# Decoder step: three-bank rotation for the query/key transposes, and a re-staggered prompt-attention pipeline that starts the page-key transposes and a retention token tile earlier

A Trainium2 kernel in raw Bass, reviewed for correctness before it was run.

## The reference

~~~python
import math
import jax, jax.numpy as jnp
from jax import lax
import numpy as np
D_MODEL = 1024
BATCH = 1
SEQ = 512
DEPTH = 2
DEC_BATCH = 8
DEC_SEQ = 4
PAST_LEN = 1024
PAGE_SIZE = 128
R_HEADS = 4
R_DK = 128
R_DV = 256
R_CHUNK = 128
R_QK = R_HEADS * R_DK
R_V = R_HEADS * R_DV
M_HEADS = 8
M_DH = 64
M_W = M_HEADS * M_DH
M_BLOCK = 256
M_TOPK = 3
M_QBLOCK = 128
ROPE_THETA = 10000.0
D_FF = -(-8 * D_MODEL // (3 * 256)) * 256
IN_WIDTH = 2 * R_QK + 2 * R_V + 3 * M_W + 2 * D_MODEL
NORM_EPS = 1e-6
kernel_name = "hybrid_retention_moba_decoder_step"
def rms_norm(x, g):
    xf = x.astype(jnp.float32)
    y = xf * lax.rsqrt(jnp.mean(xf * xf, axis=-1, keepdims=True) + NORM_EPS)
    return (y * g.astype(jnp.float32)).astype(x.dtype)
def head_rms(o):
    return o * lax.rsqrt(jnp.mean(o * o, axis=-1, keepdims=True) + NORM_EPS)
def split_proj(proj):
    widths = (R_QK, R_QK, R_V, R_V, M_W, M_W, M_W, D_MODEL, D_MODEL)
    out, start = [], 0
    for w in widths:
        out.append(proj[..., start:start + w])
        start += w
    return out
def retnet_rotate(x, pos):
    angle = 1.0 / (10000.0 ** jnp.linspace(0.0, 1.0, R_DK // 2, dtype=jnp.float32))
    ang = jnp.repeat(pos.astype(jnp.float32)[:, None] * angle[None, :], 2, axis=-1)[:, None, :]
    xf = x.astype(jnp.float32)
    rot = jnp.stack((-xf[..., 1::2], xf[..., ::2]), axis=-1).reshape(xf.shape)
    return (xf * jnp.cos(ang) + rot * jnp.sin(ang)).astype(x.dtype)
def rope(x, pos):
    half = M_DH // 2
    inv = ROPE_THETA ** (-jnp.arange(half, dtype=jnp.float32) / half)
    ang = pos.astype(jnp.float32)[:, None] * inv[None, :]
    cos, sin = jnp.cos(ang)[:, None, :], jnp.sin(ang)[:, None, :]
    xf = x.astype(jnp.float32)
    x1, x2 = xf[..., :half], xf[..., half:]
    return jnp.concatenate([x1 * cos - x2 * sin, x2 * cos + x1 * sin], axis=-1).astype(x.dtype)
def retention_chunk(q, k, v, s_prev, log_gamma):
    L = q.shape[1]
    n = jnp.arange(L, dtype=jnp.float32)
    diff = n[:, None] - n[None, :]
    decay = jnp.where(diff >= 0, jnp.exp(log_gamma[:, None, None] * jnp.maximum(diff, 0.0)), 0.0)
    qf, kf, vf = q.astype(jnp.float32), k.astype(jnp.float32), v.astype(jnp.float32)
    inner = jnp.einsum('bihd,bjhd->bhij', qf, kf) * decay[None]
    o = jnp.einsum('bhij,bjhv->bihv', inner, vf)
    q_decay = jnp.exp(log_gamma[None, :] * (n[:, None] + 1.0))
    o = o + jnp.einsum('bihd,bhdv->bihv', qf * q_decay[None, :, :, None], s_prev)
    k_decay = jnp.exp(log_gamma[None, :] * (L - 1.0 - n[:, None]))
    s_new = (jnp.exp(log_gamma * L)[None, :, None, None] * s_prev
             + jnp.einsum('bjhd,bjhv->bhdv', kf * k_decay[None, :, :, None], vf))
    return o, s_new
def retention_prompt(q, k, v, log_gamma):
    B, S = q.shape[:2]
    nc = S // R_CHUNK
    def to_chunks(t):
        return t.reshape((B, nc, R_CHUNK) + t.shape[2:]).swapaxes(0, 1)
    def step(s, xs):
        qc, kc, vc = xs
        o, s = retention_chunk(qc, kc, vc, s, log_gamma)
        return s, o
    s0 = jnp.zeros((B, R_HEADS, R_DK, R_DV), jnp.float32)
    s_fin, o = lax.scan(step, s0, (to_chunks(q), to_chunks(k), to_chunks(v)))
    return o.swapaxes(0, 1).reshape(B, S, R_HEADS, R_DV), s_fin
def moba_select(q, means, n_full, k_sel):
    s = jnp.einsum('hqd,hnd->hqn', q.astype(jnp.float32), means.astype(jnp.float32))
    cand = jnp.arange(means.shape[1])[None, None, :] < n_full[None, :, None]
    s = jnp.where(cand, s, -jnp.inf)
    _, idx = lax.top_k(s, k_sel)
    valid = idx < n_full[None, :, None]
    return idx, valid
def moba_core(q, kg, vg, valid, k_own, v_own, own_mask):
    qf = q.astype(jnp.float32) * (M_DH ** -0.5)
    s_own = jnp.einsum('hqd,hkd->hqk', qf, k_own.astype(jnp.float32))
    s_own = jnp.where(own_mask[None], s_own, -jnp.inf)
    if kg is None:
        p = jax.nn.softmax(s_own, axis=-1)
        return jnp.einsum('hqk,hkd->hqd', p, v_own.astype(jnp.float32))
    H, Q, ks, blk = kg.shape[:4]
    s_past = jnp.einsum('hqd,hqnkd->hqnk', qf, kg.astype(jnp.float32))
    s_past = jnp.where(valid[..., None], s_past, -jnp.inf).reshape(H, Q, ks * blk)
    p = jax.nn.softmax(jnp.concatenate([s_past, s_own], axis=-1), axis=-1)
    p_past = p[..., :ks * blk].reshape(H, Q, ks, blk)
    p_own = p[..., ks * blk:]
    return (jnp.einsum('hqnk,hqnkd->hqd', p_past, vg.astype(jnp.float32))
            + jnp.einsum('hqk,hkd->hqd', p_own, v_own.astype(jnp.float32)))
def moba_prompt(q, k, v):
    B, S = q.shape[:2]
    nb_pad = -(-S // M_BLOCK)
    pad = nb_pad * M_BLOCK - S
    kp = jnp.pad(k, ((0, 0), (0, pad), (0, 0), (0, 0)))
    vp = jnp.pad(v, ((0, 0), (0, pad), (0, 0), (0, 0)))
    kb = kp.reshape(B, nb_pad, M_BLOCK, M_HEADS, M_DH).transpose(0, 3, 1, 2, 4)
    vb = vp.reshape(B, nb_pad, M_BLOCK, M_HEADS, M_DH).transpose(0, 3, 1, 2, 4)
    n_cand = (S - 1) // M_BLOCK
    k_sel = min(M_TOPK, n_cand)
    means = jnp.mean(kb[:, :, :n_cand].astype(jnp.float32), axis=3) if k_sel > 0 else None
    qh = q.transpose(0, 2, 1, 3)
    nq = S // M_QBLOCK
    def one(n):
        b = n // nq
        q0 = (n % nq) * M_QBLOCK
        q_blk = lax.dynamic_slice(qh, (b, 0, q0, 0), (1, M_HEADS, M_QBLOCK, M_DH))[0]
        kb_b = lax.dynamic_index_in_dim(kb, b, 0, keepdims=False)
        vb_b = lax.dynamic_index_in_dim(vb, b, 0, keepdims=False)
        pos = q0 + jnp.arange(M_QBLOCK)
        own = q0 // M_BLOCK
        k_own = lax.dynamic_index_in_dim(kb_b, own, 1, keepdims=False)
        v_own = lax.dynamic_index_in_dim(vb_b, own, 1, keepdims=False)
        own_mask = (own * M_BLOCK + jnp.arange(M_BLOCK))[None, :] <= pos[:, None]
        if k_sel > 0:
            m_b = lax.dynamic_index_in_dim(means, b, 0, keepdims=False)
            idx, valid = moba_select(q_blk, m_b, pos // M_BLOCK, k_sel)
            kg = jax.vmap(lambda t, i: t[i])(kb_b, idx)
            vg = jax.vmap(lambda t, i: t[i])(vb_b, idx)
        else:
            kg = vg = valid = None
        return moba_core(q_blk, kg, vg, valid, k_own, v_own, own_mask)
    out = lax.map(one, jnp.arange(B * nq))
    out = out.reshape(B, nq, M_HEADS, M_QBLOCK, M_DH).transpose(0, 1, 3, 2, 4).reshape(B, S, M_W)
    return out.astype(q.dtype)
def moba_sample(q, k_new, v_new, k_pages, v_pages, page_table):
    DB, L = q.shape[:2]
    n_pages = page_table.shape[1]
    past_len = n_pages * PAGE_SIZE
    ppb = M_BLOCK // PAGE_SIZE
    n_full = past_len // M_BLOCK
    k_sel = min(M_TOPK, n_full)
    tail_page0 = n_full * ppb
    tail_len = past_len - n_full * M_BLOCK
    pos = past_len + jnp.arange(L)
    own_pos = n_full * M_BLOCK + jnp.arange(tail_len + L)
    own_mask = own_pos[None, :] <= pos[:, None]
    n_full_q = pos // M_BLOCK
    hidx = jnp.arange(M_HEADS)[:, None, None, None]
    def one(q_b, kn_b, vn_b, pt_b):
        qh = q_b.swapaxes(0, 1)
        k_tail = k_pages[pt_b[tail_page0:]].reshape(tail_len, M_HEADS, M_DH)
        v_tail = v_pages[pt_b[tail_page0:]].reshape(tail_len, M_HEADS, M_DH)
        k_own = jnp.concatenate([k_tail.astype(jnp.float32), kn_b.astype(jnp.float32)], 0).swapaxes(0, 1)
        v_own = jnp.concatenate([v_tail.astype(jnp.float32), vn_b.astype(jnp.float32)], 0).swapaxes(0, 1)
        if k_sel > 0:
            k_full = k_pages[pt_b[:n_full * ppb]].reshape(n_full, M_BLOCK, M_HEADS, M_DH)
            means = jnp.mean(k_full.astype(jnp.float32), axis=1).swapaxes(0, 1)
            idx, valid = moba_select(qh, means, n_full_q, k_sel)
            phys = pt_b[idx[..., None] * ppb + jnp.arange(ppb)]
            kg = k_pages[phys, :, hidx].reshape(M_HEADS, L, k_sel, M_BLOCK, M_DH)
            vg = v_pages[phys, :, hidx].reshape(M_HEADS, L, k_sel, M_BLOCK, M_DH)
        else:
            kg = vg = valid = None
        return moba_core(qh, kg, vg, valid, k_own, v_own, own_mask)
    out = jax.vmap(one)(q, k_new, v_new, page_table)
    return out.swapaxes(1, 2).reshape(DB, L, M_W).astype(q.dtype)
def forward(x, pos, ret_mix, attn_mix, g_mix, w_in, w_br_ret, w_br_att, w_out, g_ffn, w_gu, w_down, g_final):
    B, L = x.shape[:2]
    states = []
    for l in range(DEPTH):
        h = rms_norm(x, g_mix[l])
        proj = jnp.einsum('bld,de->ble', h, w_in[l])
        rq, rk, rv, rg, mq, mk, mv, gate_r, gate_a = split_proj(proj)
        rq = retnet_rotate(rq.reshape(B, L, R_HEADS, R_DK), pos)
        rk = retnet_rotate(rk.reshape(B, L, R_HEADS, R_DK), pos) * (R_DK ** -0.5)
        rv = rv.reshape(B, L, R_HEADS, R_DV)
        ro, r_state = ret_mix(l, rq, rk, rv)
        ro = (head_rms(ro).reshape(B, L, R_V) * jax.nn.silu(rg.astype(jnp.float32))).astype(x.dtype)
        mq = rope(mq.reshape(B, L, M_HEADS, M_DH), pos)
        mk = rope(mk.reshape(B, L, M_HEADS, M_DH), pos)
        mv = mv.reshape(B, L, M_HEADS, M_DH)
        mo = attn_mix(l, mq, mk, mv)
        merged = (jax.nn.sigmoid(gate_r) * (ro @ w_br_ret[l])
                  + jax.nn.sigmoid(gate_a) * (mo @ w_br_att[l]))
        x = x + merged @ w_out[l]
        h2 = rms_norm(x, g_ffn[l])
        gu = h2 @ w_gu[l]
        x = x + (jax.nn.silu(gu[..., :D_FF]) * gu[..., D_FF:]) @ w_down[l]
        states.append((mk, mv, r_state))
    return rms_norm(x, g_final), states
def setup_inputs(seed: int = 0) -> dict:
    key = jax.random.key(seed)
    ks = jax.random.split(key, 18)
    f32 = jnp.float32
    n_pages = PAST_LEN // PAGE_SIZE
    n_pool = (DEC_BATCH * n_pages * 5) // 4
    def nrm(k, shape, scale):
        return jax.random.normal(k, shape, f32) * scale
    perm = jax.random.permutation(ks[5], n_pool)[: DEC_BATCH * n_pages]
    return {
        "x_prompt": nrm(ks[0], (BATCH, SEQ, D_MODEL), 1.0),
        "x_sample": nrm(ks[1], (DEC_BATCH, DEC_SEQ, D_MODEL), 1.0),
        "cache_k": nrm(ks[2], (DEPTH, n_pool, PAGE_SIZE, M_HEADS, M_DH), 1.0),
        "cache_v": nrm(ks[3], (DEPTH, n_pool, PAGE_SIZE, M_HEADS, M_DH), 1.0),
        "state_ret": nrm(ks[4], (DEPTH, DEC_BATCH, R_HEADS, R_DK, R_DV), 1.0),
        "page_table": perm.reshape(DEC_BATCH, n_pages).astype(jnp.int32),
        "g_mix": 1.0 + nrm(ks[6], (DEPTH, D_MODEL), 0.02),
        "w_in": nrm(ks[7], (DEPTH, D_MODEL, IN_WIDTH), D_MODEL ** -0.5),
        "w_br_ret": nrm(ks[8], (DEPTH, R_V, D_MODEL), R_V ** -0.5),
        "w_br_att": nrm(ks[9], (DEPTH, M_W, D_MODEL), M_W ** -0.5),
        "w_out": nrm(ks[10], (DEPTH, D_MODEL, D_MODEL), D_MODEL ** -0.5),
        "g_ffn": 1.0 + nrm(ks[11], (DEPTH, D_MODEL), 0.02),
        "w_gu": nrm(ks[12], (DEPTH, D_MODEL, 2 * D_FF), D_MODEL ** -0.5),
        "w_down": nrm(ks[13], (DEPTH, D_FF, D_MODEL), D_FF ** -0.5),
        "g_final": 1.0 + nrm(ks[14], (D_MODEL,), 0.02),
    }
def reference(x_prompt, x_sample, cache_k, cache_v, state_ret, page_table,
              g_mix, w_in, w_br_ret, w_br_att, w_out, g_ffn, w_gu, w_down, g_final):
    weights = (g_mix, w_in, w_br_ret, w_br_att, w_out, g_ffn, w_gu, w_down, g_final)
    log_gamma = jnp.log1p(-jnp.exp2(-5.0 - jnp.arange(R_HEADS, dtype=jnp.float32)))
    pos_p = jnp.arange(x_prompt.shape[1])
    def ret_prompt(l, q, k, v):
        return retention_prompt(q, k, v, log_gamma)
    def att_prompt(l, q, k, v):
        return moba_prompt(q, k, v)
    y_prompt, st_p = forward(x_prompt, pos_p, ret_prompt, att_prompt, *weights)
    past_len = page_table.shape[1] * PAGE_SIZE
    pos_s = past_len + jnp.arange(x_sample.shape[1])
    def ret_sample(l, q, k, v):
        return retention_chunk(q, k, v, state_ret[l].astype(jnp.float32), log_gamma)
    def att_sample(l, q, k, v):
        return moba_sample(q, k, v, cache_k[l], cache_v[l], page_table)
    y_sample, st_s = forward(x_sample, pos_s, ret_sample, att_sample, *weights)
    k_prompt = jnp.stack([s[0] for s in st_p])
    v_prompt = jnp.stack([s[1] for s in st_p])
    state_ret_prompt = jnp.stack([s[2] for s in st_p]).astype(state_ret.dtype)
    k_sample = jnp.stack([s[0] for s in st_s])
    v_sample = jnp.stack([s[1] for s in st_s])
    state_ret_sample = jnp.stack([s[2] for s in st_s]).astype(state_ret.dtype)
    return (y_prompt, y_sample, k_prompt, v_prompt, state_ret_prompt, k_sample, v_sample, state_ret_sample)
_drawn_inputs = setup_inputs
def setup_inputs(seed=0):
    import zlib
    import numpy as np
    out = dict(_drawn_inputs(seed))
    spreads = {}
    factors = {'g_ffn': 2.758, 'g_final': 2.861}
    for name, (base, spread) in spreads.items():
        noise = np.random.default_rng([zlib.crc32(name.encode()), seed]).standard_normal(out[name].shape)
        drawn = base * np.exp(spread * noise) if base else spread * noise
        out[name] = __import__('jax').numpy.asarray(drawn.astype(out[name].dtype))
    for name, factor in factors.items():
        out[name] = (out[name] * factor).astype(out[name].dtype)
    return out
~~~

## The kernel before

This version passed the check below.

Parts that the change does not touch are left out, as marked.

~~~python
from contextlib import ExitStack, contextmanager
import numpy as np
import concourse.bass as bass
from concourse import mybir
F32 = mybir.dt.float32
F32R = mybir.dt.float32r
I32 = mybir.dt.int32
ALU = mybir.AluOpType
ACT = mybir.ActivationFunctionType
AX = mybir.AxisListType.X
P = 128
D_MODEL, SEQ, DEPTH = 1024, 512, 2
DEC_B, DEC_L, PAST, PAGE = 8, 4, 1024, 128
R_HEADS, R_DK, R_DV = 4, 128, 256
M_HEADS, M_DH, M_BLOCK = 8, 64, 256
D_FF = 2816
EPS = 1e-6
NS = DEC_B * DEC_L
N = SEQ + NS
HALF = N // 2
KT = D_MODEL // P
FT = D_FF // P
TT = SEQ // P + 1
ROWS = [P] * (TT - 1) + [NS]
ORDER = (TT - 1,) + tuple(range(TT - 1))
ORDERS = {"mqk": tuple(range(TT - 2)) + (TT - 1, TT - 2), "rqk": (0, 1, TT - 1) + tuple(range(2, TT - 1))}
KG = P // NS
def row_tile(name, f):
    return f // TT, (ORDERS.get(name, ORDER) if f < TT else ORDER)[f % TT]
UC = 256
N_PAGES = PAST // PAGE
GRP = 4
NG = DEC_B // GRP
V_STEP = NG * N_PAGES
BIG = 1e30
M_SCALE = M_DH ** -0.5
LOG_G = np.log1p(-np.exp2(-5.0 - np.arange(R_HEADS, dtype=np.float32))).astype(np.float32)
G_CHUNK = [float(x) for x in np.exp(LOG_G * np.float32(P))]
G_STEP = [float(x) for x in np.exp(LOG_G * np.float32(DEC_L))]
NC = 6
CHUNK = 8
NQ = FT // CHUNK * CHUNK
NF = FT - NQ
CUT = [CHUNK * (c + 1) for c in range(NQ // CHUNK)]
# ... lines 45 to 51 left out
STEPS = seven_steps()
NSU = len(STEPS)
STEP_OF = {f: s for s, (kind, f, _) in enumerate(STEPS) if kind == "g"}
PHASES = [("mqk", 4, 20), ("mv", 2, 10), ("rqk", 4, 20), ("rv", 4, 20), ("br_att", 8, 16), ("rg", 4, 8),
# ... lines 56 to 60 left out
NU, NT = _u, _t - 1
NX = 4 * KT + NF
# ... lines 63 to 65 left out
NSIG, NVAL = 3 * KT + FT, 2 * KT + NC + NSU
NPAIR = NQ // 2
HK = KT // 2
C_MQ, C_MV, C_RQ, C_RV, C_RG, C_GR, C_GA = 3072, 4096, 0, 1024, 2048, 4608, 5632
CA_PARTS = [("dect", 4 * P), ("qdt", 4 * P), ("cosr", TT * 64), ("sinr", TT * 64), ("cosm", TT * 32),
# ... lines 71 to 76 left out
NCA = _c
def shape_constants():
# ... lines 79 to 106 left out
    put("seqm", np.tile(b[:, None] == np.arange(DEC_B)[None], (R_HEADS, 1)))
# ... lines 108 to 115 left out
class Order:
# ... lines 117 to 121 left out
    def wait(self):
        self.eng.wait_ge(self.sem, self.base + self.n)
    def hold(self):
        hold(self.eng, self.sem, self.base + self.n)
# ... lines 126 to 133 left out
IDLE = []
# ... lines 135 to 143 left out
def build(nc, x_prompt, x_sample, cache_k, cache_v, state_ret, page_table, g_mix, w_in, w_br_ret, w_br_att,
# ... lines 145 to 154 left out
    def sem(name):
        return ctx.enter_context(nc.semaphore(name))
    XT = at("XT", [P, KT, N])
    G1 = at("G1", [P, KT, N], F32, 16512)
    XN = XT[:, :, SEQ:N]
    MVP, KSO, RKP, RVP = XT[:, 0, 0:SEQ], XT[0:NS, 1, 0:SEQ], XT[:, 2, 0:SEQ], XT[:, 3:5, 0:SEQ]
    XTD = nc.dram_tensor("x_kept", [P, KT, N], F32)
    XHOFF = top[0]
    XH, XL = at("XH", [P, KT, N], F32R), at("XL", [P, KT, N], F32R)
    RAW = at("RAW", [P, 2, 8 * UC])
    WHOFF = top[0]
    WH, WL = at("WH", [P, 2, 8 * UC], F32R), at("WL", [P, 2, 8 * UC], F32R)
    FIX = at("FIX", [P, 2 * P])
    IDENT, ONES = FIX[:, 0:P], FIX[:, P:2 * P]
    STK = at("STK", [P, NS])[:]
    GT = at("GT", [P, 40])
    TOP_RSTDB = top[0]
    RSTDB = at("RSTDB", [P, N])
    EAOFF = top[0]
    assert EAOFF == TOP_RSTDB + 4 * N
    EA = at("EA", [P, 2, N])
    EB = at("EB", [P, 2, N])
    SM = at("SM", [P, 96])
    RT, RTK, VAR = SM[:, 0:5], SM[:, 5:10], SM[:, 10:15]
    NM, RSUM, RINV = SM[:, 20:24], SM[:, 36:40], SM[:, 92:96]
    SSQ, RMS, RRS = SM[:, 24:28], SM[:, 28:32], SM[:, 32:36]
    BS, BM, PEN, BIAS, EQ = SM[:, 40:44], SM[:, 44:49], SM[:, 50:54], SM[:, 54:59], SM[:, 60:64]
    SUM0 = SM[:, 40:45]
    T1A, ES, SRI, MHALF = SM[:, 64:66], SM[:, 68:73], SM[:, 74:76], SM[:, 80:85]
    PTAB = at("PTAB", [1, DEC_B * N_PAGES], I32)
    XS = EA[:, 0, 0:512].rearrange("p (a c) -> p a c", a=2)
    RO1, RO2 = EA[:, 1, 0:256], EA[:, 1, 256:512]
    DIAG = EA[:].rearrange("p a n -> p (a n)")[:, 0:TT * P].rearrange("p (t c) -> p t c", t=TT)
# ... lines 188 to 190 left out
    KQ = at("KQ", [P, 4, 7, 2, HALF], F32R, R0)
    K2, K3 = row_at(14), row_at(21)
    XP = at("XP", [P, KT, N], F32, row_at(28))
    VB = at("VB", [P, 6, HALF], F32, row_at(40))
    FIN0, FIN1 = at("FIN0", [P, 1, 2, N], F32R, row_at(43)), at("FIN1", [P, NF - 1, 2, N], F32R, R0)
    HIDDEN_HI = [FIN0[:, 0, 0, :]] + [FIN1[:, k, 0, :] for k in range(NF - 1)]
    HIDDEN_LO = [FIN0[:, 0, 1, :]] + [FIN1[:, k, 1, :] for k in range(NF - 1)]
    def quadrant_pair(name, off):
        return (at(f"{name}H", [P, HK, HALF], F32R, off), at(f"{name}L", [P, HK, HALF], F32R, off + 4 * HK * HALF))
    QUAD = 8 * HK * HALF
# ... lines 201 to 203 left out
    XF = at("XF", [P, KT, N], F32, row_at(28))
    SF = [at(f"SF{i}", [P, HK, HALF], F32, K2 + 4 * N + 4 * HK * HALF * i) for i in range(2)]
    CH = at("CH", [P, 16, 512], F32R, WHOFF)
# ... lines 207 to 211 left out
    XTF = nc.dram_tensor("x_parked", [P, KT, N], F32)
    CL = at("CL", [P, NCA], F32, R0)
    R1 = R0 + NCA * 4 + 32 & ~31
    MOH, MOL = at("MOH", [P, 4, N], F32R, R1), at("MOL", [P, 4, N], F32R, R1 + 16 * N)
    GREG = R1 + 32 * N
    RK = at("RK", [P, TT - 1, 512], F32, GREG)
    RKS = at("RKS", [P, P], F32, GREG + 8192)
    RV = at("RV", [P, TT - 1, 1024], F32, GREG + TT * 2048)
    RVS = at("RVS", [P, 256], F32, GREG + TT * 2048 + 16384)
    RQ = at("RQ", [P, TT, 512], F32, GREG + TT * 6144)
    ROT = at("ROT", [P, KT, N], F32, GREG + TT * 6144)
    MH, ML = at("MH", [P, KT, N], F32R, GREG + TT * 6144), at("ML", [P, KT, N], F32R, GREG)
    ROREG = GREG + TT * 6144 + 4 * KT * N
    RTT = at("RTT", [P, KT, N], F32, ROREG)
    ROH, ROL = at("ROH", [P, KT, N], F32R, ROREG), at("ROL", [P, KT, N], F32R, R1)
    QM = at("QM", [P, 4, 256], F32, GREG)
    KM = at("KM", [P, DEC_B, P], F32, GREG + 4096)
    S0 = at("S0", [P, 4, 4, 256], F32, GREG + TT * 2048)
    ST = at("ST", [P, 4, 256], F32, ROREG + 4 * KT * N)
    SGATE = at("SGATE", [P, KT, NS], F32, ROREG + 4 * KT * N + 4096)
    MT = at("MT", [P, 8, SEQ], F32, GREG)
    QK = at("QK", [P, TT, 1024], F32, GREG + 20480)
    PR = at("PR", [P, 3, 2, 512], F32, GREG + 20480)
    PT = at("PT", [P, 2, 2, 512], F32, GREG + 32768)
    KTT = [at(f"KTT{i}", [P, GRP, 4, P], F32, GREG + TT * 2048 + i * 8192) for i in range(2)]
    PG = at("PG", [P, 2, GRP, 512], F32, GREG + 40960)
    PGE = at("PGE", [P, GRP, 512], F32, EAOFF)
    MV = at("MV", [P, TT - 1, 512], F32, GREG + 57344)
    SP_ = [at(f"SP_{g}", [P, PAST + NS], F32, GREG + 57344 + g * 4608) for g in range(NG)]
    PTS = [at(f"PTS{g}", [P, 9, P], F32, GREG + 57344 + g * 4608) for g in range(NG)]
    OS = at("OS", [P, 512], F32, GREG + 66560)
    MVS = at("MVS", [P, 512], F32, GREG + 68608)
    OWNK = at("OWNK", [P, 4, NS], F32, GREG + 70656)
    QB = at("QB", [P, 4, 256], F32, EAOFF + 8 * N)
    XIN = at("XIN", [P, TT, D_MODEL], F32, GREG)
    GIN = at("GIN", [40, P], F32, GREG + TT * 4096)
    XSQ = at("XSQ", [P, TT, D_MODEL], F32, GREG + TT * 4096 + 512)
    YO = at("YO", [P, TT, D_MODEL], F32, GREG)
    GD = at("GD", [P, KT, P], F32, EAOFF)
    PS = ctx.enter_context(nc.psum_tensor("PS", [P, 8, 512], F32))
# ... lines 252 to 255 left out
    IND, QD = CL[:, a:a + 512], CL[:, a + 512:a + 1024]
# ... lines 257 to 325 left out
    def diag(t, row):
        a = t[:, 0, 0:4]
        return bass.AP(a.tensor, a.offset + 0, [list(a.ap[0]), [256, 4], [36, 8], [1, 4]])
    def own_query(hp, z):
        return QB[64 * z:64 * z + 64, hp, :].rearrange("p (b c) -> p b c", c=32)[:, :, 8 * hp + 4 * z:8 * hp + 4 * z + 4]
    def page_slot(r):
        if r < V_STEP:
            used = [r % 2 == q % 2 for q in range(r)]
            return r % 2, PG[:, r % 2], sum(used), V_STEP // 2 + len(range(r % 2, V_STEP, 3))
        slot, before = (r - V_STEP) % 3, (r - V_STEP) // 3
        keys = V_STEP // 2 if slot < 2 else 0
        buf = PG[:, slot] if slot < 2 else PGE[:]
        return slot, buf, keys + before, keys + len(range(slot, V_STEP, 3))
    def row_bank(name, f):
        if name == "rqk" and f < 2:
            return 1, slice(f * UC, (f + 1) * UC)
        return (3, 6)[f % 2], slice(0, UC)
    X_PIECES = (slice(0, 256), slice(256, 512), slice(512, D_MODEL))
    def first_bank(f):
        return {4: 5, 5: 7}.get(f, f % 4)
    def out_pair(t):
        return (0, 2, 6, 4, 0)[t]
    def value_tiles(g, p):
        step, out = g * N_PAGES + p, []
        for r in ((0, 1) if step == 0 else (step + 1,) if step + 1 < 4 * (TT - 1) else ()):
            u, i = divmod(r, TT - 1)
            out += [u * TT, u * TT + 1] if i == 0 else [u * TT + 1 + i]
        return out
# ... lines 354 to 357 left out
    def pages(eng, lay, seqs, arrived, between=None):
        for r in range(4 * N_PAGES):
# ... lines 360 to 362 left out
            for b in seqs:
                if r >= V_STEP + 3:
                    hold(eng, pvs_page, lay * 64 + 4 * (r - V_STEP - 3) + b + 1)
                elif r >= V_STEP + 2:
                    hold(eng, sc_done, lay * 18 + 18)
                    hold(eng, rot_free, lay * 40 + 42)
# ... lines 369 to 466 left out
    def _(pool):
# ... lines 468 to 477 left out
        for lay in range(DEPTH):
            pool.memset(QB[:], 0.0).then_inc(qb_zero, 1)
            hold(pool, rot_free, lay * 40 + 22)
            pool.dma_start(k_prompt[bass.ds(lay, 1)].rearrange("o b (t p) h d -> p (o b t) (h d)", p=P),
                           QK[:, 0:TT - 1, 512:1024]).then_inc(kp_out, 16)
            hold(pool, tile_free, lay * NT + T0["rqk"] + 2)
            pool.dma_start(v_prompt[bass.ds(lay, 1)].rearrange("o b (t p) h d -> p (o b t) (h d)", p=P),
# ... lines 485 to 534 left out
    def _(pe):
        def square_sums(count, bank=4):
            pe.wait_ge(sq_added, 8 * count)
            for t in range(TT - 1):
# ... lines 539 to 542 left out
            last.then_inc(nsum, 1)
        def spread(count, banks):
            pe.wait_ge(ndiag, count)
            for t in range(TT - 1):
# ... lines 547 to 572 left out
        for lay in range(DEPTH):
            def split_ready(u):
                pe.wait_ge(lo_ready, lay * NU + u + 1 + 2)
            def sample_part(u, bank, parts):
                raw = RAW[:, u % 2, :].rearrange("p (k c) -> p k c", c=UC)
                pe.wait_ge(xn_ready, lay + 1)
# ... lines 579 to 614 left out
            def first_tile(f):
# ... lines 616 to 631 left out
                last.then_inc(tile_done, 1)
            def token_part(name, f, ks):
                u, t = row_tile(name, f)
                n = ROWS[t]
# ... lines 636 to 651 left out
            def feature_tile(tile, pair, slot, cols, c0, kts, rhs, first=True, final=True, part=None,
# ... lines 653 to 658 left out
                for i, k in enumerate(kts):
                    if part is not None and k not in part:
                        continue
                    for a, w, x in ((0, wh, hi), (1, wh, lo), (2, wl, hi)):
                        for h in range(2):
                            block = x[k] if isinstance(x, list) else x[:, k, :]
                            last = pe.matmul(PS[:, 2 * pair + h, 0:HALF], w[:, i, c0:c0 + P],
                                             block[:, h * HALF:(h + 1) * HALF],
                                             start=first and i == 0 and a == 0,
                                             stop=final and i == len(kts) - 1 and a == 2)
                if final:
                    last.then_inc(tile_done, 1)
# ... lines 671 to 676 left out
                feature_tile(tile + 1, 2 * slot + 1, slot, UC, P, kk, rhs, final=False, part=kk[:6])
                pe.wait_ge(x_lo, x_at)
                feature_tile(tile, 2 * slot, slot, UC, 0, kk, rhs, first=False, part=kk[6:])
                feature_tile(tile + 1, 2 * slot + 1, slot, UC, P, kk, rhs, first=False, part=kk[6:])
            def unit2(u, slot, tile, kts, rhs):
                split_ready(u)
                feature_tile(tile, 2 * slot, slot, UC, 0, kts, rhs)
                feature_tile(tile + 1, 2 * slot + 1, slot, UC, P, kts, rhs)
            def transposes(srcs, base, pairs, between):
                for j, src in enumerate(srcs):
                    if j >= 2:
                        done = tr_act if j % 2 == 0 else tr_dve
                        pe.wait_ge(done, lay * 8 + base // 2 + j // 2)
                    for t, n in enumerate(ROWS):
                        bank = pairs[j % 2][t == TT - 1]
                        if t < TT - 1:
                            pe.transpose(PS[:, bank, t * P:(t + 1) * P], src(t), IDENT)
                        else:
                            pe.matmul(PS[:, bank, 0:NS], src(t), STK, start=True, stop=True).then_inc(tr_done, 1)
                    between(j)
                if base:
                    to_columns(1)
                pe.wait_ge(tr_act, lay * 8 + base // 2 + 4)
                pe.wait_ge(tr_dve, lay * 8 + base // 2 + 4)
            first_tiles()
            for f in range(3, 6 * TT):
                first_tile(f)
            pe.wait_ge(rot_free, lay * 40 + 22)
            def rows_of(a, j):
                return lambda t: a[:, t, j * P:(j + 1) * P]
            def key_rows(h):
                return lambda t: RK[:, t, h * P:(h + 1) * P] if t < TT - 1 else RKP[:, h * P:(h + 1) * P]
            def sample_kv(j):
                if j == 3:
                    pe.wait_ge(tile_free, lay * NT + T0["rqk"] + 2)
                    pe.matmul(PS[0:NS, 0, :], STK, QK[:, TT - 1, 512:1024], start=True, stop=True).then_inc(own_done, 1)
                if j == 7:
                    pe.matmul(PS[0:NS, 1, :], STK, MVP, start=True, stop=True).then_inc(own_done, 1)
            def sample_rkv(j):
                if j == 3:
                    for h in range(R_HEADS):
                        pe.matmul(PS[NS * h:NS * h + NS, 0, 0:P], STK, RKP[:, h * P:(h + 1) * P], start=True, stop=True)
                    for h in range(R_HEADS):
                        last = pe.matmul(PS[NS * h:NS * h + NS, 1, 0:UC], STK, RVP[:, h // 2, h % 2 * UC:(h % 2 + 1) * UC],
                                         start=True, stop=True)
                    last.then_inc(rs_done, 1)
            transposes([rows_of(QK, j) for j in range(8)], 0, ((4, 5), (6, 7)), sample_kv)
            def scores(s):
                hp, t = divmod(s, 4)
                if s >= 2:
                    pe.wait_ge(s_exp, lay * 16 + s - 1)
                for z in range(2):
                    r = slice(64 * z, 64 * z + 64)
                    last = pe.matmul(PS[:, 2 + 2 * (s % 2) + z, 0:(t + 1) * P], MT[r, hp, t * P:(t + 1) * P],
                                     MT[r, 4 + hp, 0:(t + 1) * P], start=True, stop=True)
                last.then_inc(s_done, 1)
            def turn_probs(s):
                t = s % 4
                pe.wait_ge(s_prob, lay * 16 + s + 1)
                if s == 0:
                    pe.wait_ge(rt_taken, 2 * lay + 1)
                if s:
                    pe.wait_ge(pt_evac, lay * 16 + s)
                for z in range(2):
                    for kt in range(t + 1):
                        last = pe.transpose(PS[:, 6 + z, kt * P:(kt + 1) * P],
                                            PR[:, s % 3, z, kt * P:(kt + 1) * P], IDENT)
                last.then_inc(pt_done, 1)
            def attend(s):
                hp, t = divmod(s, 4)
                pe.wait_ge(pt_evac, lay * 16 + s + 1)
                if t == 0 and hp >= 2:
                    pe.wait_ge(mo_lo, lay * 4 + hp - 1)
                elif t == 0 and hp == 0:
                    pe.wait_ge(own_act, lay * 2 + 1)
                elif t == 0:
                    pe.wait_ge(tile_free, lay * NT + T0["rqk"] + 4)
                for kt in range(t + 1):
                    for z in range(2):
                        last = pe.matmul(PS[64 * z:64 * z + 64, hp % 2, t * P:(t + 1) * P],
                                         MV[:, kt, (2 * hp + z) * 64:(2 * hp + z + 1) * 64],
                                         PT[:, s % 2, z, kt * P:(kt + 1) * P], start=kt == 0, stop=kt == t)
                if t == 3:
                    last.then_inc(pv_done, 1)
            scores(0)
            scores(1)
            spread(2 * lay + 1, (6, 7))
            pe.wait_ge(own_act, lay * 2 + 2)
            token_part("rqk", 0, kk)
            for s in range(16):
                if s + 2 < 16:
                    scores(s + 2)
                if s == 3:
                    token_part("rqk", 1, kk[6:])
                if s >= 2:
                    attend(s - 2)
                if s == 1:
                    pe.wait_ge(tile_free, lay * NT + T0["rqk"] + 3)
                    token_part("rqk", 1, kk[:3])
                if s == 2:
                    token_part("rqk", 1, kk[3:6])
                turn_probs(s)
            attend(14)
            token_part("rqk", 2, kk)
            attend(15)
            def turn_keys(q, seqs):
                r = q
                slot, buf, before, per = page_slot(r)
                if seqs[0] == 0:
                    pe.wait_ge(page_in[slot], (lay * per + before + 1) * 32)
                else:
                    pe.wait_ge(page_in_b[slot], (lay * per + before + 1) * 32)
                for b in seqs:
                    c = 4 * q + b
                    if c >= 3:
                        pe.wait_ge(kt_act, lay * 64 + c - 2)
                    elif c:
                        pe.wait_ge(mo_lo, lay * 4 + 2 + c)
                    for hp in range(4):
                        last = pe.transpose(PS[:, (c + 2) % 3, hp * P:(hp + 1) * P],
                                            buf[:, b, hp * P:(hp + 1) * P], IDENT)
                    last.then_inc(kt_done, 1)
            def key_scores(q):
                g, p = q // 8, q % 8
                pe.wait_ge(kt_act, lay * 64 + 4 * q + 4)
                if q == N_PAGES:
                    pe.wait_ge(e_done, lay * 2 + 1)
                for hp in range(4):
                    for b in range(GRP):
                        last = pe.matmul(PS[32 * b:32 * b + 32, 4 + p // 4, (p % 4) * P:(p % 4 + 1) * P],
                                         QB[:, hp, (g * GRP + b) * 32:(g * GRP + b + 1) * 32],
                                         KTT[q % 2][:, b, hp, :], start=hp == 0, stop=hp == 3)
                last.then_inc(sc_done, 1)
                if p == N_PAGES - 1:
                    for hp in range(4):
                        for b in range(GRP):
                            last = pe.matmul(PS[32 * b:32 * b + 32, 7, g * NS:(g + 1) * NS],
                                             QB[:, hp, (g * GRP + b) * 32:(g * GRP + b + 1) * 32],
                                             OWNK[:, hp, :], start=hp == 0, stop=hp == 3)
                    last.then_inc(sc_done, 1)
            turn_keys(0, (0, 1))
            turn_keys(0, (2, 3))
            for q in range(NG * N_PAGES):
                if q == N_PAGES:
                    for f in range(N_PAGES + 3, N_PAGES + 5):
                        token_part("rqk", f, kk)
                if q + 1 < NG * N_PAGES:
                    turn_keys(q + 1, (0, 1))
                if q + 1 < NG * N_PAGES:
                    token_part("rqk", filler(q), kk[:4])
                    turn_keys(q + 1, (2, 3))
                    token_part("rqk", filler(q), kk[4:])
                key_scores(q)
            def turn_sample_probs(g):
# ... lines 831 to 1001 left out
            def seven(s):
# ... lines 1003 to 1012 left out
                def moving(q, k, low):
                    if kind == "g":
                        return (Q11, QS1, QS2, Q12, QS3, QS4, Q22)[q][low][:, k, :]
                    return KQ[:, k, (0, 3, 4, 1, 5, 6, 2)[q], low, :]
                def product(n, w, bank, start=False):
                    if s == 0:
                        pe.wait_ge(q_lo, lay * 7 + n)
# ... lines 1020 to 1076 left out
    def _(act):
        def x_parts(m, gcol, ready, squared):
            hold(act, *ready)
            hold(act, sq_added, squared)
            act.activation(EB[:, 0, :], XT[:, m, :], ACT.Square).then_inc(sq_ready, 1)
            act.activation(XH[:, m, :], XT[:, m, :], ACT.Copy, scale=GT[:, gcol]).then_inc(hi_val, 1)
        act.dma_start(GIN[0:16, :], g_mix.rearrange("l (m p) -> (l m) p", p=P)).then_inc(g_in, 16)
        act.dma_start(GIN[16:32, :], g_ffn.rearrange("l (m p) -> (l m) p", p=P)).then_inc(g_in, 16)
# ... lines 1085 to 1101 left out
        for lay in range(DEPTH):
# ... lines 1103 to 1107 left out
            def ahead(name, i, j, per, n=8 * UC):
                split(2 * i + (U0[name] + j + 1), (j + 1) % 2, n,
                      (tile_done, lay * NT + T0[name] + per * j + i * (2 * per)))
            def done(tile):
                act.wait_ge(tile_done, lay * NT + tile + 1)
            def value_tile(name, f, dst, bank):
                u, t = row_tile(name, f)
                act.wait_ge(tile_done, lay * NT + T0[name] + f + 1)
                act.activation(dst[:, u * UC:(u + 1) * UC], PS[:, bank, 0:UC],
                               ACT.Copy, scale=RT[:, t:t + 1]).then_inc(tile_free, 1)
            def to_rotate(f):
                u, t = row_tile("rqk", f)
                act.wait_ge(tile_done, lay * NT + T0["rqk"] + f + 1)
                act.wait_ge(rot_free, lay * 40 + 20 + f + 1)
                bank, cols = row_bank("rqk", f)
                act.activation(XS[:, f % 2, :], PS[:, bank, cols], ACT.Copy,
                               scale=(RT if u < 2 else RTK)[:, t:t + 1]).then_inc(tile_free, 1)
            for u in range(4):
                ahead("mqk", u // 2, u % 2, TT)
                if u == 0:
                    act.wait_ge(rt_ready, lay + 1)
                for f in range(u * TT, (u + 1) * TT):
                    t = row_tile("mqk", f)[1]
                    done(T0["mqk"] + f)
                    act.wait_ge(rot_free, lay * 40 + f + 1)
                    act.activation(XS[:, f % 2, :], PS[:, first_bank(f), 0:UC], ACT.Copy,
                                   scale=RT[:, t:t + 1]).then_inc(tile_free, 1)
            act.wait_ge(xt_kept, lay * 16 + 16)
            for j in range(2):
                ahead("mv", 0, j, TT)
                for f in range(j * TT, (j + 1) * TT):
                    t = row_tile("mv", f)[1]
                    value_tile("mv", f, MV[:, t, :] if t < TT - 1 else MVP, first_bank(4 * TT + f))
            act.wait_ge(qb_zero, lay + 1)
            for j in range(0, 8, 2):
                act.wait_ge(tr_done, lay * 16 + j + 1)
                act.activation(MT[:, j, :], PS[:, 4, :], ACT.Copy, scale=-M_SCALE if j < 4 else 1.0)
                if j < 4:
                    for z in range(2):
                        last = act.activation(own_query(j, z), PS[64 * z:64 * z + 64, 5, 0:NS]
                                              .rearrange("p (b q) -> p b q", q=DEC_L), ACT.Copy)
                else:
                    last = act.activation(OWNK[:, j - 4, :], PS[:, 5, 0:NS], ACT.Copy)
                last.then_inc(tr_act, 1)
            def exp(s):
                w = (s % 4 + 1) * P
                act.wait_ge(s_max, lay * 16 + s + 1)
                if s >= 3:
                    act.wait_ge(pt_done, lay * 16 + s - 2)
                for z in range(2):
                    c = 2 * (s % 2) + z
                    last = act.activation(PR[:, s % 3, z, 0:w], PS[:, 2 + c, 0:w], ACT.Exp, bias=NM[:, c:c + 1],
                                          scale=-1.0, accum_out=RSUM[:, c:c + 1])
                last.then_inc(s_exp, 1)
            for j, dst in enumerate((KSO, MVS[0:NS, :])):
                act.wait_ge(own_done, lay * 2 + j + 1)
                act.activation(dst, PS[0:NS, j, :], ACT.Copy).then_inc(own_act, 1)
            act.wait_ge(kp_out, lay * 16 + 16)
            def attended(hp):
                act.wait_ge(pv_done, lay * 4 + hp + 1)
                act.activation(MOH[:, hp, 0:SEQ], PS[:, hp % 2, :], ACT.Copy).then_inc(mo_hi, 1)
            exp(0)
            for s in range(16):
                hp, t = divmod(s, 4)
                if s + 1 < 16:
                    exp(s + 1)
                if s == 0:
                    to_rotate(0)
                act.wait_ge(pt_done, lay * 16 + s + 1)
                act.activation(PT[:, s % 2, :, 0:(t + 1) * P], PS[:, 6:8, 0:(t + 1) * P], ACT.Copy).then_inc(pt_evac, 1)
                if t == 1 and hp:
                    attended(hp - 1)
                if s == 4:
                    to_rotate(1)
            attended(3)
            def exp_group(g):
                act.wait_ge(sel_ready, lay * 2 + g + 1)
                if g == 0:
                    act.wait_ge(kv_out, lay * 48 + 48)
                for k in range(4):
                    act.activation(SP_[g][:, k * 256:(k + 1) * 256],
                                   PS[:, 4 + k // 2, (k % 2) * 256:(k % 2 + 1) * 256],
                                   ACT.Exp, bias=BIAS[:, k:k + 1], scale=M_SCALE, accum_out=ES[:, k:k + 1])
                act.activation(SP_[g][:, PAST:PAST + NS], PS[:, 7, g * NS:(g + 1) * NS], ACT.Exp,
                               bias=BIAS[:, 4:5], scale=M_SCALE, accum_out=ES[:, 4:5]).then_inc(e_done, 1)
            def keys_turned(q, seqs):
                for b in seqs:
# ... lines 1195 to 1199 left out
            def split_at(name, j):
                v = U0[name] + j
                split(v, j % 2, 8 * UC, (tile_done, lay * NT + T0["rqk"] + (v - 1 - U0["rqk"]) * TT))
            def sample_probs_turned(g):
                act.wait_ge(pts_done, lay * 2 + g + 1)
# ... lines 1205 to 1231 left out
            def sample_value(f):
                h = f // TT
                act.wait_ge(tile_done, lay * NT + T0["rv"] + f + 1)
                act.activation(RVP[:, h // 2, h % 2 * UC:(h % 2 + 1) * UC], PS[:, row_bank("rv", f)[0], 0:UC],
                               ACT.Copy, scale=RT[:, TT - 1:TT]).then_inc(tile_free, 1)
            def value(f):
                t = row_tile("rv", f)[1]
# ... lines 1239 to 1256 left out
            for j in range(0, 8, 2):
                act.wait_ge(tr_done, lay * 16 + 8 + j + 1)
                act.activation(RTT[:, j, 0:SEQ], PS[:, 6, :], ACT.Copy)
                act.activation(RTT[:, j, SEQ:N], PS[:, 7, 0:NS], ACT.Copy).then_inc(tr_act, 1)
                if j == 4:
                    act.wait_ge(rs_done, lay + 1)
# ... lines 1263 to 1304 left out
            act.wait_ge(rms_ready, lay * 5 + 5)
            act.activation(QM[:, 0, :], PS[:, 5, 0:256], ACT.Copy, scale=RRS[:, 0:1]).then_inc(o_scaled, 1)
            ahead("br_ret", 0, 0, 2)
            act.wait_ge(ot_done, lay * 5 + 5)
# ... lines 1309 to 1464 left out
        for t, n in enumerate(ROWS):
            act.wait_ge(tr_done, DEPTH * 16 + t + 1)
            act.activation(YO[0:n, t, 0:512], PS[0:n, out_pair(t), :], ACT.Copy,
                           scale=RT[0:n, t:t + 1]).then_inc(y_act, 1)
    @block.vector
    def _(dve):
# ... lines 1471 to 1474 left out
        RB = halves(RSTDB[:])
        def variance(count, bank=4):
            dve.wait_ge(nsum, count)
            dve.tensor_scalar(VAR, PS[:, bank, 0:TT], 1.0 / D_MODEL, EPS, ALU.mult, ALU.add).then_inc(nvar, 1)
        def spread_rt(count):
            dve.wait_ge(nrt, count)
# ... lines 1481 to 1518 left out
        for lay in range(DEPTH):
# ... lines 1520 to 1530 left out
            def ahead(name, i, j, n=8 * UC):
                split(2 * i + (U0[name] + j + 1), (j + 1) % 2, n)
            def rotate(src, dst, cos, sin, n, heads, pairs, before):
                s = pairs(src)
                w = s[0].shape[-1]
# ... lines 1536 to 1560 left out
            for u in range(4):
# ... lines 1562 to 1564 left out
                for f in range(u * TT, (u + 1) * TT):
                    t = row_tile("mqk", f)[1]
                    dve.wait_ge(tile_free, lay * NT + T0["mqk"] + f + 3)
                    rotate(XS[:, f % 2, :], QK[:, t, u * UC:(u + 1) * UC], cl("cosm")[:, t * 32:(t + 1) * 32],
                           cl("sinm")[:, t * 32:(t + 1) * 32], P, 4, rope_pairs, lay * 40 + f + 2)
            for j in range(2):
                ahead("mv", 0, j)
            dve.wait_ge(rot_free, lay * 40 + 22)
            spread_rt(2 * lay + 1)
            dve.wait_ge(qb_zero, lay + 1)
            for j in range(1, 8, 2):
                dve.wait_ge(tr_done, lay * 16 + j + 1)
                if j < 4:
                    dve.tensor_scalar(MT[:, j, :], PS[:, 6, :], -M_SCALE, None, ALU.mult)
                    for z in range(2):
                        last = dve.tensor_copy(own_query(j, z), PS[64 * z:64 * z + 64, 7, 0:NS]
                                               .rearrange("p (b q) -> p b q", q=DEC_L))
                else:
                    dve.tensor_copy(MT[:, j, :], PS[:, 6, :])
                    last = dve.tensor_copy(OWNK[:, j - 4, :], PS[:, 7, 0:NS])
                last.then_inc(tr_dve, 1)
            def row_max(s):
                t, b = s % 4, s % 2
                dve.wait_ge(s_done, lay * 16 + s + 1)
                d = PS[:, 2 + 2 * b:4 + 2 * b, t * P:(t + 1) * P]
                own.mark(dve.tensor_tensor(d, d, cl("causal").unsqueeze(1).to_broadcast([P, 2, P]), ALU.add))
                own.wait()
                dve.tensor_reduce(NM[:, 2 * b:2 * b + 2], PS[:, 2 + 2 * b:4 + 2 * b, 0:(t + 1) * P], AX,
                                  ALU.min).then_inc(s_max, 1)
# ... lines 1594 to 1600 left out
            for s in range(16):
                hp, t, b = s // 4, s % 4, s % 2
                dve.wait_ge(s_exp, lay * 16 + s + 1)
                own.mark(dve.reciprocal(RINV[:, 2 * b:2 * b + 2], RSUM[:, 2 * b:2 * b + 2]))
                own.wait()
                for z in range(2):
                    p = PR[:, s % 3, z, 0:(t + 1) * P]
                    last = dve.tensor_scalar(p, p, RINV[:, 2 * b + z:2 * b + z + 1], None, ALU.mult)
                last.then_inc(s_prob, 1)
                if s + 2 < 16:
                    row_max(s + 2)
                if t == 2 and hp:
                    attended(hp - 1)
            attended(3)
            def select(g):
                blocks = PS[:, 4:6, :].rearrange("p a (k c) -> p (a k) c", c=M_BLOCK)
                mine = PS[:, 7, g * NS:(g + 1) * NS]
                dve.wait_ge(sc_done, lay * 18 + 9 * g + 9)
                own.mark(dve.tensor_tensor(mine, mine, cl("own")[:, g * NS:(g + 1) * NS], ALU.add))
                own.mark(dve.tensor_reduce(BS, blocks, AX, ALU.add))
                own.mark(dve.tensor_reduce(BM[:, 0:4], blocks, AX, ALU.max))
# ... lines 1622 to 1635 left out
                own.wait()
                own.mark(dve.tensor_scalar(BIAS[:, 4:5], T1A[:, 0:1], -M_SCALE, None, ALU.mult))
                own.wait()
                dve.tensor_scalar(BIAS[:, 0:4], PEN, BIAS[:, 4:5], None, ALU.add).then_inc(sel_ready, 1)
# ... lines 1640 to 1659 left out
            def rotated(f):
                u, t = row_tile("rqk", f)
                dve.wait_ge(tile_free, lay * NT + T0["rqk"] + f + 3)
                c = slice(u % 2 * UC, (u % 2 + 1) * UC)
                dst = RQ[:, t, c] if u < 2 else RK[:, t, c] if t < TT - 1 else RKP[:, c]
# ... lines 1665 to 1704 left out
            for j in range(1, 8, 2):
                dve.wait_ge(tr_done, lay * 16 + 8 + j + 1)
                dve.tensor_copy(RTT[:, j, 0:SEQ], PS[:, 2, :])
                dve.tensor_copy(RTT[:, j, SEQ:N], PS[:, 3, 0:NS]).then_inc(tr_dve, 1)
                if j == 3:
                    dve.wait_ge(rs_done, lay + 1)
                    dve.tensor_scalar(RKS[:], PS[:, 0, 0:P], cl("kdecs"), None, ALU.mult).then_inc(kd_ready, 1)
            attended_sample(1)
            for t in range(TT - 1):
                k = RK[:, t, :].rearrange("p (h c) -> p h c", c=P)
                dve.tensor_tensor(k, k, cl("kdec").unsqueeze(2).to_broadcast([P, 4, P]), ALU.mult).then_inc(kd_ready, 1)
            dve.wait_ge(tr_act, lay * 8 + 8)
            dve.wait_ge(tr_dve, lay * 8 + 8)
            def decayed(c):
                dve.wait_ge(o_done, lay * 4 + c)
# ... lines 1720 to 1727 left out
            def out_turned(c):
                dve.wait_ge(ot_done, lay * 5 + c + 1)
                dve.tensor_copy(ROT[:, 4:8, c * P:(c + 1) * P], PS[:, 6, :].rearrange("p (k c) -> p k c", c=P))\
                    .then_inc(ot_dve, 1)
            def done(tile):
                dve.wait_ge(tile_done, lay * NT + tile + 1)
            def scaled(tile, p, dst):
# ... lines 1735 to 2078 left out
LAYER_MARKS = 117
def kernel(**inputs):
# ... lines 2081 to 2088 left out
    args = [nc.dram_tensor(f"in_{n}", a.shape, mybir.dt.from_np(a.dtype), kind="ExternalInput").ap()
# ... lines 2090 to 2093 left out
    args += [nc.dram_tensor(f"out_{i}", s, F32, kind="ExternalOutput").ap() for i, s in enumerate(outs)]
# ... lines 2095 to 2098 left out
~~~

## The change

The change aims to keep the tensor engine from stalling around prompt attention. The eight query/key column transposes rotate over three PSUM bank pairs (`QK_BANKS`) instead of two, so the third transpose need not wait for the first evacuation. In the attention loop, turning the probabilities and attending each move one trip later than the scores, with the ACT and DVE loops shifted to match. The third `rqk` token tile and the first two page-key transposes move into the tail of that loop, each behind a wait that frees its bank.

~~~diff
--- before.py
+++ after.py
@@ -339,8 +339,9 @@
     def row_bank(name, f):
         if name == "rqk" and f < 2:
             return 1, slice(f * UC, (f + 1) * UC)
         return (3, 6)[f % 2], slice(0, UC)
+    QK_BANKS = ((4, 5), (6, 7), (2, 3))
     X_PIECES = (slice(0, 256), slice(256, 512), slice(512, D_MODEL))
     def first_bank(f):
         return {4: 5, 5: 7}.get(f, f % 4)
     def out_pair(t):
@@ -682,14 +683,16 @@
                 split_ready(u)
                 feature_tile(tile, 2 * slot, slot, UC, 0, kts, rhs)
                 feature_tile(tile + 1, 2 * slot + 1, slot, UC, P, kts, rhs)
             def transposes(srcs, base, pairs, between):
+                w = len(pairs)
                 for j, src in enumerate(srcs):
-                    if j >= 2:
-                        done = tr_act if j % 2 == 0 else tr_dve
-                        pe.wait_ge(done, lay * 8 + base // 2 + j // 2)
+                    if j >= w:
+                        pe.wait_ge((tr_act, tr_dve)[(j - w) % 2], lay * 8 + base // 2 + (j - w) // 2 + 1)
+                    elif j == 2:
+                        pe.wait_ge(tile_free, lay * NT + T0["rqk"])
                     for t, n in enumerate(ROWS):
-                        bank = pairs[j % 2][t == TT - 1]
+                        bank = pairs[j % w][t == TT - 1]
                         if t < TT - 1:
                             pe.transpose(PS[:, bank, t * P:(t + 1) * P], src(t), IDENT)
                         else:
                             pe.matmul(PS[:, bank, 0:NS], src(t), STK, start=True, stop=True).then_inc(tr_done, 1)
@@ -719,9 +722,9 @@
                     for h in range(R_HEADS):
                         last = pe.matmul(PS[NS * h:NS * h + NS, 1, 0:UC], STK, RVP[:, h // 2, h % 2 * UC:(h % 2 + 1) * UC],
                                          start=True, stop=True)
                     last.then_inc(rs_done, 1)
-            transposes([rows_of(QK, j) for j in range(8)], 0, ((4, 5), (6, 7)), sample_kv)
+            transposes([rows_of(QK, j) for j in range(8)], 0, QK_BANKS, sample_kv)
             def scores(s):
                 hp, t = divmod(s, 4)
                 if s >= 2:
                     pe.wait_ge(s_exp, lay * 16 + s - 1)
@@ -757,29 +760,8 @@
                                          MV[:, kt, (2 * hp + z) * 64:(2 * hp + z + 1) * 64],
                                          PT[:, s % 2, z, kt * P:(kt + 1) * P], start=kt == 0, stop=kt == t)
                 if t == 3:
                     last.then_inc(pv_done, 1)
-            scores(0)
-            scores(1)
-            spread(2 * lay + 1, (6, 7))
-            pe.wait_ge(own_act, lay * 2 + 2)
-            token_part("rqk", 0, kk)
-            for s in range(16):
-                if s + 2 < 16:
-                    scores(s + 2)
-                if s == 3:
-                    token_part("rqk", 1, kk[6:])
-                if s >= 2:
-                    attend(s - 2)
-                if s == 1:
-                    pe.wait_ge(tile_free, lay * NT + T0["rqk"] + 3)
-                    token_part("rqk", 1, kk[:3])
-                if s == 2:
-                    token_part("rqk", 1, kk[3:6])
-                turn_probs(s)
-            attend(14)
-            token_part("rqk", 2, kk)
-            attend(15)
             def turn_keys(q, seqs):
                 r = q
                 slot, buf, before, per = page_slot(r)
                 if seqs[0] == 0:
@@ -789,14 +771,43 @@
                 for b in seqs:
                     c = 4 * q + b
                     if c >= 3:
                         pe.wait_ge(kt_act, lay * 64 + c - 2)
-                    elif c:
+                    elif c == 0:
+                        pe.wait_ge(s_exp, lay * 16 + 15)
+                    else:
                         pe.wait_ge(mo_lo, lay * 4 + 2 + c)
                     for hp in range(4):
                         last = pe.transpose(PS[:, (c + 2) % 3, hp * P:(hp + 1) * P],
                                             buf[:, b, hp * P:(hp + 1) * P], IDENT)
                     last.then_inc(kt_done, 1)
+            scores(0)
+            scores(1)
+            spread(2 * lay + 1, (6, 7))
+            pe.wait_ge(own_act, lay * 2 + 2)
+            token_part("rqk", 0, kk)
+            for s in range(17):
+                if s + 2 < 16:
+                    scores(s + 2)
+                if s == 3:
+                    token_part("rqk", 1, kk[6:])
+                if s == 15:
+                    pe.wait_ge(s_exp, lay * 16 + 15)
+                    token_part("rqk", 2, kk)
+                if s >= 3:
+                    attend(s - 3)
+                if s == 1:
+                    pe.wait_ge(tile_free, lay * NT + T0["rqk"] + 3)
+                    token_part("rqk", 1, kk[:3])
+                if s == 2:
+                    token_part("rqk", 1, kk[3:6])
+                if s == 16:
+                    turn_keys(0, (0,))
+                if s:
+                    turn_probs(s - 1)
+            attend(14)
+            turn_keys(0, (1,))
+            attend(15)
             def key_scores(q):
                 g, p = q // 8, q % 8
                 pe.wait_ge(kt_act, lay * 64 + 4 * q + 4)
                 if q == N_PAGES:
@@ -813,9 +824,8 @@
                             last = pe.matmul(PS[32 * b:32 * b + 32, 7, g * NS:(g + 1) * NS],
                                              QB[:, hp, (g * GRP + b) * 32:(g * GRP + b + 1) * 32],
                                              OWNK[:, hp, :], start=hp == 0, stop=hp == 3)
                     last.then_inc(sc_done, 1)
-            turn_keys(0, (0, 1))
             turn_keys(0, (2, 3))
             for q in range(NG * N_PAGES):
                 if q == N_PAGES:
                     for f in range(N_PAGES + 3, N_PAGES + 5):
@@ -1140,15 +1150,16 @@
                     value_tile("mv", f, MV[:, t, :] if t < TT - 1 else MVP, first_bank(4 * TT + f))
             act.wait_ge(qb_zero, lay + 1)
             for j in range(0, 8, 2):
                 act.wait_ge(tr_done, lay * 16 + j + 1)
-                act.activation(MT[:, j, :], PS[:, 4, :], ACT.Copy, scale=-M_SCALE if j < 4 else 1.0)
+                full_bank, sample_bank = QK_BANKS[j % 3]
+                act.activation(MT[:, j, :], PS[:, full_bank, :], ACT.Copy, scale=-M_SCALE if j < 4 else 1.0)
                 if j < 4:
                     for z in range(2):
-                        last = act.activation(own_query(j, z), PS[64 * z:64 * z + 64, 5, 0:NS]
+                        last = act.activation(own_query(j, z), PS[64 * z:64 * z + 64, sample_bank, 0:NS]
                                               .rearrange("p (b q) -> p b q", q=DEC_L), ACT.Copy)
                 else:
-                    last = act.activation(OWNK[:, j - 4, :], PS[:, 5, 0:NS], ACT.Copy)
+                    last = act.activation(OWNK[:, j - 4, :], PS[:, sample_bank, 0:NS], ACT.Copy)
                 last.then_inc(tr_act, 1)
             def exp(s):
                 w = (s % 4 + 1) * P
                 act.wait_ge(s_max, lay * 16 + s + 1)
@@ -1166,16 +1177,17 @@
             def attended(hp):
                 act.wait_ge(pv_done, lay * 4 + hp + 1)
                 act.activation(MOH[:, hp, 0:SEQ], PS[:, hp % 2, :], ACT.Copy).then_inc(mo_hi, 1)
             exp(0)
-            for s in range(16):
-                hp, t = divmod(s, 4)
+            for s in range(17):
                 if s + 1 < 16:
                     exp(s + 1)
                 if s == 0:
                     to_rotate(0)
-                act.wait_ge(pt_done, lay * 16 + s + 1)
-                act.activation(PT[:, s % 2, :, 0:(t + 1) * P], PS[:, 6:8, 0:(t + 1) * P], ACT.Copy).then_inc(pt_evac, 1)
+                    continue
+                hp, t = divmod(s - 1, 4)
+                act.wait_ge(pt_done, lay * 16 + s)
+                act.activation(PT[:, (s - 1) % 2, :, 0:(t + 1) * P], PS[:, 6:8, 0:(t + 1) * P], ACT.Copy).then_inc(pt_evac, 1)
                 if t == 1 and hp:
                     attended(hp - 1)
                 if s == 4:
                     to_rotate(1)
@@ -1573,16 +1585,17 @@
             spread_rt(2 * lay + 1)
             dve.wait_ge(qb_zero, lay + 1)
             for j in range(1, 8, 2):
                 dve.wait_ge(tr_done, lay * 16 + j + 1)
+                full_bank, sample_bank = QK_BANKS[j % 3]
                 if j < 4:
-                    dve.tensor_scalar(MT[:, j, :], PS[:, 6, :], -M_SCALE, None, ALU.mult)
+                    dve.tensor_scalar(MT[:, j, :], PS[:, full_bank, :], -M_SCALE, None, ALU.mult)
                     for z in range(2):
-                        last = dve.tensor_copy(own_query(j, z), PS[64 * z:64 * z + 64, 7, 0:NS]
+                        last = dve.tensor_copy(own_query(j, z), PS[64 * z:64 * z + 64, sample_bank, 0:NS]
                                                .rearrange("p (b q) -> p b q", q=DEC_L))
                 else:
-                    dve.tensor_copy(MT[:, j, :], PS[:, 6, :])
-                    last = dve.tensor_copy(OWNK[:, j - 4, :], PS[:, 7, 0:NS])
+                    dve.tensor_copy(MT[:, j, :], PS[:, full_bank, :])
+                    last = dve.tensor_copy(OWNK[:, j - 4, :], PS[:, sample_bank, 0:NS])
                 last.then_inc(tr_dve, 1)
             def row_max(s):
                 t, b = s % 4, s % 2
                 dve.wait_ge(s_done, lay * 16 + s + 1)
@@ -1608,9 +1621,9 @@
                     last = dve.tensor_scalar(p, p, RINV[:, 2 * b + z:2 * b + z + 1], None, ALU.mult)
                 last.then_inc(s_prob, 1)
                 if s + 2 < 16:
                     row_max(s + 2)
-                if t == 2 and hp:
+                if t == 3 and hp:
                     attended(hp - 1)
             attended(3)
             def select(g):
                 blocks = PS[:, 4:6, :].rearrange("p a (k c) -> p (a k) c", c=M_BLOCK)
~~~

## The check

The check is the build for the chip, then a run in the instruction-level simulator with its race detector on. The run must end, and the outputs must be finite and agree with the reference within bounds. The ways it can end:

A. it passes
B. a data race: two accesses to the same memory (SBUF, PSUM or DRAM) that nothing orders, a PSUM bank conflict among them
C. a semaphore race: a wait that different increments can meet, or an increment or clear that is not ordered with a wait and can change what the wait sees
D. deadlock or hang: instructions wait on each other for ever, whether the build finds the cycle, the simulator stops, or the run times out
E. NaN or inf turns up in an output or on the way
F. wrong values: finite, but they differ from the reference by more than the check allows
G. a read of memory that was never written or still holds another tile's data, or an access out of bounds
H. the build refuses the kernel: no space, an operand or instruction that the hardware rules do not allow, or a check of the builder such as low-precision accumulation
I. the chip stops the program with an error

## The review, before the run

**Query/key transposes.**
- PE, ACT and DVE all index `QK_BANKS[j % 3]`; ACT still takes even j and DVE odd j.
- The reuse wait `(tr_act, tr_dve)[(j - w) % 2]` at `(j - w) // 2 + 1` gives, for j=3..7: act 1, dve 1, act 2, dve 2, act 3. Those are exactly the evacuations of j-3.
- With w=2 it reduces to the old `j // 2`, so a later two-pair call is unchanged.
- The closing waits for 4 and 4 free every bank before `scores(0)` writes banks 2 and 3.

**New use of banks 2 and 3 at j=2.** The wait is `tile_free, lay * NT + T0["rqk"]`, two less than the `+ 2` in `sample_kv`.
- `tile_free` runs two ahead: DVE waits `f + 3` for tile f. So this value means 28 of the 30 first tiles are evacuated.
- `first_bank` is f % 4 here. The last users of banks 2 and 3 are f=26 and 27; the missing f=28 and 29 sit in banks 0 and 1. The count is exact.
- ACT evacuates those tiles before it waits on `tr_done`, so there is no cycle.

**Attention loop.** Trip s on PE runs scores(s+2), attend(s-3), turn_probs(s-1). Over 17 trips, turn_probs covers 0..15 and attend 0..13; 14 and 15 follow.
- PT: ACT writes slot `(s - 1) % 2` after `pt_done` ≥ s. attend(s-3), the slot's last reader, precedes turn_probs(s-1) on PE. Safe.
- PR: exp(s+1) waits for turn_probs(s-2), issued in PE trip s-1. Safe, and not cyclic.
- Banks 6 and 7: each turn waits for `pt_evac` of the one before. turn_probs(0) still waits `rt_taken`.
- NM and RSUM: DVE's order of reciprocal then `row_max(s + 2)` is unchanged.
- ACT skips evacuation at s=0 and evacuates s-1 afterwards: 16 increments of `pt_evac`.

**Head evacuation.**
- ACT `attended(0)` runs at s=6. attend(3) is in PE trip 6, before turn_probs(5), which ACT has already waited for.
- DVE now does it at t == 3, so s=7, 11 and 15, then `attended(3)`: still four.
- attend(8) in PE trip 11 needs `mo_lo` 1 from DVE trip 7. attend(12) in trip 15 needs 2 from DVE trip 11. Neither loops back.

**Bank 1.** `to_rotate(0)` at ACT s=0 frees tile 0 before PE starts tile 1 at s=1. `to_rotate(1)` at ACT s=4 precedes attend(4) in PE trip 7, which waits `T0["rqk"] + 4`.

**Early token tile 2.** `row_bank` gives bank 3, last used by scores(14). `s_exp` ≥ 15 means exp(14) has read it, and row_max(14) came before that.

**Early page keys.**
- c=0 uses bank 2 behind the same `s_exp` 15.
- c=1 uses bank 0 behind `mo_lo` 3, head pair 2's evacuation, while attend(15) writes bank 1.
- c=2 uses bank 1 behind `mo_lo` 4, after attend(15). c=3 waits for c=0's evacuation.
- KTT[0] overlaps MT, but ACT fills it after its loop; scores(15) was issued in PE trip 13.
- PG starts at GREG+40960, where PT ends, and stops where MV starts. An early read hits no live attention buffer.

**Least trust: `turn_keys(0, (1,))`.** Since `seqs[0]` is 1, it waits on `page_in_b`, the semaphore for sequences 2 and 3.
- Data for sequence 1 is still ordered, because `turn_keys(0, (0,))` already waited 32 on `page_in`, both DMAs of that pair.
- A reload for r=2 into sequence 0's part after `kt_done` 1 cannot disturb a wait already met.
- The extra wait now stands before attend(15). It would hang only if the first page load were held on attention's end. The visible holds concern late r, and PG's layout gives no reason for such a hold at r=0. The issuing code is partly hidden, so some risk stays.

**Smaller points.** No `own.mark` call is added or removed in the visible hunks, so `LAYER_MARKS` should hold. Arithmetic and shapes are unchanged. `turn_keys` is defined before its first call.

Chances: A 0.85, B 0.05, C 0.02, D 0.05, E 0.005, F 0.01, G 0.005, H 0.005, I 0.005.

Forecast: A

## The result

The version passed the check. It also gave the right result on a Trainium2 chip.

## Which parts matter

Each of these was run through the same check:

- the change without its part at lines 793 to 799 (from `elif c:`) of the kernel before: deadlocked ("DeadlockException: Deadlock detected! / simulate(): machine quiescent with 41 timeline(s) still parked — deadlock: /   core 0 I-20709: parked on DeviceAcquire { device: Engine { engine: Activation, component: WAIT_STAGE }, role: OTHER, parts: DeviceParts { mask: 65535, mode: 0 } }")
- the change without its part at lines 1170 to 1177 (from `for s in range(16):`) of the kernel before: passed the check

## Why

The version passed the check and gave the right result on a Trainium2 chip. The ordering below is read from the printed lines. The left-out runs settle only two points, given at the end.

**Three bank pairs.** PE, ACT and DVE all take the pair from `QK_BANKS[j % 3]`. PE reuses a pair only after `pe.wait_ge((tr_act, tr_dve)[(j - w) % 2], ...)`, which for j = 3 to 7 names act 1, dve 1, act 2, dve 2, act 3. Those are the evacuations of j-3. ACT or DVE left on its old fixed banks would have read another transpose's data (not run).

**First use of banks 2 and 3.** The wait is `tile_free, lay * NT + T0["rqk"]`, where `T0["rqk"]` lies 20 + 10 = 30 tiles after `T0["mqk"]` and the count runs two ahead. It therefore means 28 tiles freed. By `f % 4`, tiles 26 and 27 are the last in banks 2 and 3, and 28 and 29 lie in banks 0 and 1. A count one lower would leave bank 3 open to a race (not run).

**PT slots.** In PE trip s, `attend(s - 3)` comes before `turn_probs(s - 1)`. ACT overwrites slot `(s - 1) % 2` only after `pt_done` reaches s. The Trainium skill's TensorE page says matmuls complete in program order, so the slot's last reader has finished by then. With the two calls swapped, ACT could write PT under a matmul still reading it (not run).

**Early tile 2 and early page keys.** Tile 2 writes bank 3 behind `pe.wait_ge(s_exp, lay * 16 + 15)` in trip 15. That wait means exp(14), the last reader of banks 2 and 3, is done. Trip 14's `turn_probs(13)` waits for `s_prob` 14, which covers exp(13), and for `pt_evac` 13, which the new ACT loop issues after exp(14). The explicit wait names exp(14) itself instead of resting on ACT's order; in the old ACT loop `pt_evac` 13 comes before exp(14). The same wait under `elif c == 0:` repeats one already met on PE in trip 15. For c = 1, `mo_lo` 3 frees bank 0 while `attend(15)` writes bank 1.

**`page_in_b` for sequence 1.** `turn_keys(0, (1,))` takes the else branch because `seqs[0]` is 1. The run ended and the race detector stayed silent, so this wait neither hung nor left the data unordered. The loading code is partly left out, so its exact counts are not visible.

**The runs with a part left out.**
- Without the part at lines 793 to 799, the run deadlocked. That span covers the `elif c:` edit and the point where the new PE loop is inserted, while the old loop is removed by another part. Read so, PE issues no `scores` at all.
  - PE goes from `transposes` to `turn_keys(0, (2, 3))`, whose c = 2 needs `mo_lo` 4. On DVE that count belongs with the head evacuations, which end at `attended(3)`, after the attention loop.
  - On DVE, `row_max` waits on `s_done` before that point. On ACT, `exp(0)` waits on `s_max`, which `row_max` would give.
  - So PE waits for DVE, DVE waits for scores PE never issues, and ACT waits for DVE. The message names only ACT's `WAIT_STAGE`; the rest is from the code.
- With the ACT loop left as `range(16)`, the check passed. The two orders differ in whether exp(s+2) goes before or after the evacuation of s, and in `to_rotate(1)`, which follows the evacuation of 3 in the new loop and of 4 in the old one. Either order meets its waits, so the ACT shift is not needed for correctness.

**Not settled.** No run removes a single wait, so no run proves which of the new waits are needed. The deadlock says the loop must exist, not that its stagger is the only safe one. No timing is shown, so any gain is unknown.

## On a chip

The chip run gave the right result, which closes the question for that run only. The Trainium skill's PSUM page says two engines meeting in one bank and quadrant can return wrong data, near the edge of the overlap even without an error. Bank safety at other timings therefore rests on the waits in the code rather than on that run.

## The review in hindsight

The forecast was right. The deciding steps were the counts: 28 of 30 tiles freed before banks 2 and 3 are written, and exp(14) tied to `s_exp` 15 before bank 3 takes tile 2. The order of `attend(s - 3)` before `turn_probs(s - 1)` closed the PT slots.

It named `turn_keys(0, (1,))` as the place of least trust, found the semaphore mismatch, and showed why the data stays ordered. The result bears that out.

Two small points are missing. It puts c = 0 behind "the same `s_exp` 15" without adding that PE has already met that wait in trip 15. It also checks the shifted ACT loop only as written. The run with the old ACT loop passed, so that shift is a scheduling choice and not a condition of safety.

The claim that ACT fills KTT after its loop was stated without its reason. The code gives one: `keys_turned` is defined after the call `attended(3)`.

## What to carry to other kernels

When a software pipeline gains a stage, list for each buffer slot the last reader and the signal that lets the next writer in, and check that in the new order the signal can fire only after that reader has completed. When work moves earlier, recount whether the waits it used to stand behind still come first; here the change writes out `s_exp` 15 before the moved tile 2. An engine whose loop was re-staggered alongside need not depend on the shift: here the old ACT loop passed with the new PE loop.
